# A change to a kernel

A Trainium2 kernel in raw Bass. Each change is traced through the code before it is run; then its result is given, and at the end why.

## The inputs

From the reference program:

~~~python
D_MODEL = 1024
BATCH = 1
SEQ = 512
DEPTH = 4
CHUNK = 64
QBLOCK = 128
ROPE_THETA = 10000.0
NORM_EPS = 1e-6
N_MIXERS = 3
A_HEADS = 8
A_QK_DIM = 64
A_V_DIM = 2 * A_QK_DIM
A_WIDTH = A_HEADS * A_V_DIM
A_QK_WIDTH = A_HEADS * 2 * A_QK_DIM
A_IN = 2 * A_QK_WIDTH + A_WIDTH + A_WIDTH
B_WIDTH = D_MODEL
B_CONV = 31
B_IN = 3 * B_WIDTH
C_HEADS = 8
C_NOPE = 128
C_ROPE = 64
C_QK = C_NOPE + C_ROPE
C_V = 128
C_Q_LORA = 256
C_KV_LORA = 128
C_WIDTH = C_HEADS * C_V
C_IN = C_Q_LORA + C_KV_LORA + C_ROPE + C_WIDTH
N_A = (DEPTH + 2) // 3
N_B = (DEPTH + 1) // 3
N_C = DEPTH // 3
DEPTH_2 = 2
GRID_W = 64
CTX_LEN = 256
N_EVEN = (DEPTH_2 + 1) // 2
N_ODD = DEPTH_2 // 2
EPS = 1e-6
CHUNK_2 = 128
D_A = D_MODEL
A_GROUPS = 8
A_GROUP_DIM = D_A // A_GROUPS
D_B = D_MODEL
HYENA_ORDER = 2
SHORT_CONV = 3
FILTER_EMB = 33
FILTER_BANDS = (FILTER_EMB - 1) // 2
FILTER_HIDDEN = 64
DECAY_TARGET = 1e-2
FAST_DECAY_PCT = 0.3
SLOW_DECAY_PCT = 1.5
HEAD_DIM = 128
N_HEADS = D_MODEL // HEAD_DIM
def setup_inputs(seed=0):
    out = dict(first_inputs(seed))
    for name, value in second_inputs(seed + 1).items():
        if name != "x":
            out[name + "_2"] = value
    return out
def setup_inputs(seed=0):
    import zlib
    import numpy as np
    out = dict(_drawn_inputs(seed))
    spreads = {}
    factors = {'b_b_in': 3.141,
     'b_conv_b': 2.937,
     'b_ln_b': 4.838,
     'c_norm_g': 4.516,
     'c_cq_norm_g': 7.579,
     'c_ckv_norm_g': 4.888,
     'c_q_norm_g': 6.356,
     'c_k_norm_g': 6.575,
     'gmlp_ln_g_2': 3.204,
     'gmlp_ln_b_2': 3.15,
     'gmlp_b_s_2': 193.39}
    for name, (base, spread) in spreads.items():
        noise = np.random.default_rng([zlib.crc32(name.encode()), seed]).standard_normal(out[name].shape)
        drawn = base * np.exp(spread * noise) if base else spread * noise
        out[name] = __import__('jax').numpy.asarray(drawn.astype(out[name].dtype))
    for name, factor in factors.items():
        out[name] = (out[name] * factor).astype(out[name].dtype)
    return out
~~~

## The kernel

This version passes the check below. Parts that the changes do not touch are left out, as marked.

~~~python
import math
from contextlib import ExitStack
import numpy as np
import concourse.bass as bass
from concourse import mybir
F32 = mybir.dt.float32
F32R = mybir.dt.float32r
BF16 = mybir.dt.bfloat16
ALU = mybir.AluOpType
ACT = mybir.ActivationFunctionType
AX = mybir.AxisListType
P = 128
D = 1024
KT = D // P
LAT = 512
# ... lines 16 to 19 left out
EPS = 1e-6
FAR = 1.0e30
LATENT = [(0, LAT)]
BOTH = [(0, LAT), (LAT, CTX)]
# ... lines 24 to 27 left out
CONV = 31
UP_COLS = 2 * 1536 + 2048
def layout(entries):
    at, out = 0, {}
# ... lines 32 to 35 left out
VEC, VEC_COLS = layout(
# ... lines 37 to 39 left out
    + [("n1", 2 * KT), ("n2", 2 * KT), ("g_ln_g", KT), ("g_ln_b", KT), ("h_conv_w", 72), ("h_conv_b", 24)]
# ... lines 41 to 48 stand in the diff
    def at(self, n):
        return n + self.base
class Uses:
    def __init__(self, bank=(0,) * 8, pairs=0, guard=(None, None), splits=0):
        self.bank, self.pairs, self.guard, self.splits = list(bank), pairs, list(guard), splits
# ... lines 54 to 57 left out
    def full(self, b, n=0):
        return n + (self.bank[b] + 2)
    def landed(self, n=0):
        return n * 16 + 16 * (self.pairs + 1)
    def add(self, banks, n=1):
# ... lines 63 to 70 left out
def loop(engine, n, body, first=0):
# ... lines 72 to 76 left out
class Core:
    def __init__(self, nc, ctx):
# ... lines 79 to 81 left out
        self.con = self.sb("con", CON_COLS)
        self.slot = [self.sb(f"slot{s}", SLOT) for s in range(2)]
# ... lines 84 to 89 stand in the diff
        self.high = [ctx.enter_context(nc.semaphore(f"slot_high{s}")) for s in range(2)]
        self.low = [ctx.enter_context(nc.semaphore(f"slot_low{s}")) for s in range(2)]
        self.landed = [ctx.enter_context(nc.semaphore(f"landed{s}")) for s in range(2)]
    def sb(self, name, width, ctx=None, rows=P, dt=F32, side="left"):
        self.places += 1
        return (ctx or self.ctx).enter_context(self.nc.sbuf_tensor(f"{name}_{self.places}", [rows, width], dt,
                                                                   side=side))
    def hold_slots(self, ctx, side):
        self.slot_high, self.slot_low = ([self.sb(f"slot_{n}{s}", SLOT, ctx, dt=F32R, side=side) for s in range(2)]
# ... lines 99 to 101 left out
    def named(self, name):
# ... lines 103 to 108 stand in the diff
        return self.con[rows, CON[name] + at:CON[name] + at + width]
    def end(self, uses, **counts):
        kept = uses[0]
        assert all(u.bank == kept.bank for u in uses), [u.bank for u in uses]
        self.uses = kept.copy()
        pairs = {u.pairs for u in uses if u.pairs != min(x.pairs for x in uses)} or {kept.pairs}
        self.uses.pairs = pairs.pop()
        self.uses.splits = max(u.splits for u in uses)
        self.uses.guard = next((u.guard for u in uses if u.pairs == self.uses.pairs), kept.guard)
        for name, n in counts.items():
            self.counts_of[name].base += n
# ... lines 120 to 131 left out
    def bank(self, s, t, r=0):
# ... lines 133 to 183 left out
    def each(self, k, engine, u, body, close=True):
# ... lines 185 to 202 left out
        at = slice(kt * self.stride + c, kt * self.stride + c + n)
# ... lines 204 to 206 left out
class Feed:
# ... lines 208 to 213 left out
    def scalar(self, k, act):
        made, high = k.named("tile_made"), k.named("tile_high")
        for y, place in enumerate(self.places):
# ... lines 217 to 220 left out
            act.activation(self.operand.tile(*place)[0], self.whole(y), ACT.Identity,
                           bias=self.shift(y) if self.shift else 0.0).then_inc(high.sem, 1)
    def vector(self, k, dve):
        made, high, low = k.named("tile_made"), k.named("tile_high"), k.named("tile_low")
        def build(y):
            if self.make and y < len(self.places):
                if y >= 4:
                    dve.wait_ge(low.sem, low.at(y - 3))
# ... lines 229 to 235 stand in the diff
            h, l = self.operand.tile(*place)
            if self.shift:
                ins = dve.scalar_tensor_tensor(l, self.whole(y), self.shift(y), h.bitcast(F32), ALU.add, ALU.subtract)
# ... lines 239 to 244 stand in the diff
        return dict(tile_high=n, tile_low=n, **({"tile_made": n} if self.make and not self.await_made else {}))
class SplitPairs(Pairs):
# ... lines 247 to 276 left out
    def take_low(self, k, dve, u, i, s):
# ... lines 278 to 332 left out
def halve_first(k, engine, u, split, phase, s):
    if s in phase.halved:
        return
    if split == "take_high":
        phase.take_high(k, engine, u, 0, s)
    else:
        phase.take_low(k, engine, u, 0, s)
# ... lines 340 to 345 left out
def drive(k, engine, u, split, work, begun=False, unrolled=False, follow=None):
    starts = []
    for phase, _ in work:
# ... lines 349 to 358 left out
    for p, (phase, _) in enumerate(work):
# ... lines 360 to 379 left out
class Norm:
# ... lines 381 to 395 stand in the diff
                    at = kt * TOK + c
                    act.wait_ge(normed.sem, normed.at(r * KT + kt + 1))
                    act.activation(k.H[:, at:at + n], k.H[:, at:at + n], ACT.Identity,
                                   bias=self.shift(r, kt)).then_inc(shifted.sem, 1)
        u.add([7 - r for r in range(n_r)])
    def tensor(self, k, pe, u):
        squares = k.named("squares")
        for r, (c, n) in enumerate(self.ranges):
            pe.wait_ge(k.drained[7 - r], u.free(7 - r))
            for kt in range(KT):
                pe.wait_ge(squares.sem, squares.at(r * KT + kt + 1))
                mm = pe.matmul(k.ps[7 - r][:, 0:n], k.c("mean"), k.H[:, kt * TOK + c:kt * TOK + c + n],
                               start=kt == 0, stop=kt == KT - 1)
# ... lines 409 to 422 stand in the diff
                dve.scalar_tensor_tensor(k.H[:, at:at + n], k.X[:, at:at + n], self.gain(r, kt),
                                         k.rstd[:, c:c + n], ALU.mult, ALU.mult).then_inc(normed.sem, 1)
        u.add([7 - r for r in range(len(self.ranges))])
    def await_all(self, k, engine):
        done = k.named("shifted" if self.shift else "normed")
# ... lines 428 to 434 stand in the diff
        self.operand, self.ranges, self.phase, self.summed, self.given = operand, ranges, phase, summed, given
        self.order = [(kt, r) for kt in range(KT) for r in range(len(ranges))]
        self.gain = gain
        self.feed = Feed(operand, [(kt, *ranges[r]) for kt, r in self.order], make=self.make,
                         shift=(lambda y: shift(self.order[y][1], self.order[y][0])) if shift else None)
    def make(self, y, dst):
        (kt, r), (_, c, n) = self.order[y], self.feed.places[y]
# ... lines 442 to 445 left out
    def full(self, u, r):
        return u.full(7 - r, -1 if self.summed else 0)
    def scalar(self, k, act, u):
        if not (self.summed or self.given):
            self.square(k, act)
        halve_first(k, act, u, "take_high", self.phase, 0)
        if not self.given:
            self.take_roots(k, act, u)
        halve_first(k, act, u, "take_high", self.phase, 1)
# ... lines 455 to 460 stand in the diff
            if y >= 4:
                act.wait_ge(added.sem, added.at(y - 3))
# ... lines 463 to 472 stand in the diff
        squares, added = k.named("squares"), k.named("square_added")
        for b in self.banks():
            pe.wait_ge(k.drained[b], u.free(b))
        for y, (kt, r) in enumerate(self.order):
            n = self.ranges[r][1]
            pe.wait_ge(squares.sem, squares.at(y + 1))
            mm = pe.matmul(k.ps[7 - r][:, 0:n], k.c("mean"), self.operand.ring[y % 4][:, 0:n],
                           start=kt == 0, stop=kt == KT - 1)
            if kt < KT - 1:
                mm.then_inc(added.sem, 1)
            else:
                mm.then_inc(k.filled[7 - r], 1)
# ... lines 485 to 518 stand in the diff
        self.operand, self.ranges, self.summed, self.given = ring, ranges, False, False
        self.order = [(kt, r) for kt in range(KT) for r in range(len(ranges))]
    def square_some(self, k, act, steps):
        squares, added = k.named("squares"), k.named("square_added")
        for y in steps:
            kt, r = self.order[y]
            c, n = self.ranges[r]
            if y >= 4:
                act.wait_ge(added.sem, added.at(self.added_by(y - 4)))
            act.activation(self.operand.ring[y % 4][:, 0:n], k.X[:, kt * TOK + c:kt * TOK + c + n], ACT.Square)\
               .then_inc(squares.sem, 1)
    def added_by(self, y):
        return sum(kt < KT - 1 for kt, _ in self.order[:y + 1])
    def add_some(self, k, pe, u, steps):
        squares, added = k.named("squares"), k.named("square_added")
        for y in steps:
# ... lines 535 to 538 left out
            pe.wait_ge(squares.sem, squares.at(y + 1))
            mm = pe.matmul(k.ps[7 - r][:, 0:n], k.c("mean"), self.operand.ring[y % 4][:, 0:n],
                           start=kt == 0, stop=kt == KT - 1)
            if kt < KT - 1:
                mm.then_inc(added.sem, 1)
            else:
# ... lines 545 to 551 stand in the diff
class TailSquares:
    def __init__(self, k, ctx, ring, phase):
        self.k, self.ring, self.phase = k, ring, phase
        self.sum = k.sb("square_sum", LAT, ctx)
        self.squared, self.added = k.named("tail_squared"), k.named("tail_added")
    def scalar(self, act):
        k, p = self.k, self.phase
# ... lines 559 to 564 stand in the diff
                act.activation(self.ring[f % 4][:, 0:LAT], k.X[:, f * TOK:f * TOK + LAT], ACT.Square)\
                   .then_inc(self.squared.sem, 1)
        return square
    def pool(self, pool):
        for f in range(1, 6):
            pool.wait_ge(self.squared.sem, self.squared.at(f + 1))
            if f > 1:
                pool.wait_ge(self.added.sem, self.added.at(f - 1))
            pool.tensor_tensor(self.sum[:, :], self.ring[0][:, 0:LAT] if f == 1 else self.sum[:, :],
                               self.ring[f % 4][:, 0:LAT], ALU.add).then_inc(self.added.sem, 1)
    def tensor(self, pe, u):
        k = self.k
        pe.wait_ge(k.drained[7], u.free(7))
        pe.wait_ge(self.added.sem, self.added.at(5))
# ... lines 579 to 583 left out
    def counts(self):
        return dict(tail_squared=KT, tail_added=5)
class Conditioning:
    def __init__(self, k, ctx, w, lit_rows, tiles, plan, fetch_at=None, raw=None, first=False, after=None, junk=None,
                 queue=""):
        self.k, self.weight, self.tiles, self.plan = k, w["mod"], list(tiles), plan
        self.fetch_at, self.after = fetch_at, after
# ... lines 591 to 598 left out
        self.cond_in, self.lit, self.lit_stored, self.spread, self.summed = (k.named(n) for n in (
            queue + "cond_landed", "cond_lit", "cond_stored", "mod_spread", "mod_summed"))
# ... lines 601 to 604 left out
    def load(self, sp, fetch):
        for n, tile in enumerate(self.tiles):
            if n >= self.RAW:
                sp.wait_ge(self.summed.sem, self.summed.at(n - self.RAW + 1))
# ... lines 609 to 619 left out
    def sum_tile(self, dve, n):
# ... lines 621 to 627 left out
        for kind in self.kinds[n]:
# ... lines 629 to 631 left out
            dve.tensor_tensor_reduce(raw if last else self.junk, raw, self.cond[:, kind * D:(kind + 1) * D], 1.0,
                                     k.v("mod_b", self.tiles[n]), ALU.mult, ALU.add, k.mod[:, at:at + 1])\
               .then_inc(self.summed.sem if last else self.spread.sem, 1)
    def beside(self, dve, body, steps, held=False):
        def turn(u, i, s):
            if held and (i, s) == (0, 0):
                dve.wait_ge(self.summed.sem, self.summed.at(sum(self.plan[:steps[0, 0]])))
# ... lines 639 to 644 left out
            if self.after and step == len(self.plan) - 1:
                dve.wait_ge(self.summed.sem, self.summed.at(len(self.tiles)))
                self.after(dve)
        return turn
    def vector(self, dve, u, phase, add, follow):
# ... lines 650 to 661 left out
        if self.after:
            dve.wait_ge(self.summed.sem, self.summed.at(done))
            self.after(dve)
        add(start, 1, 1)
    def counts(self):
        n = len(self.tiles)
        counts = {self.queue + "cond_landed": 16, "mod_spread": sum(map(len, self.kinds)) - n, "mod_summed": n}
        counts.update({f"{self.queue}mod_landed{x}": 16 * len(range(x, n, self.RAW)) for x in range(self.RAW)})
        return dict(counts, cond_lit=1, cond_stored=16) if self.first else counts
# ... lines 671 to 673 left out
        at = (layer * 48 + (8 + 24 * which)) * 2 + kind
# ... lines 675 to 713 left out
        self.value, self.causal, self.out, self.neg_lam, self.ssq = value, causal, out, neg_lam, ssq
# ... lines 715 to 927 left out
    def counts(self):
        counts = dict(head_staged0=4 * self.staged_by, head_staged1=4 * self.staged_by, least_found=32, scores_made=32 * self.per, scores_taken=32 * self.per, inverse_ready=32,
                    probs_ready=32 if self.maps == 2 or self.wide else 0, mix_step=32 if self.maps == 2 or self.wide else 0,
                    output_squared=32 if self.ssq is not None else 0, masks_in0=16 * len(self.masks[0]), masks_in1=16 * len(self.masks[1]))
        return {name: n for name, n in counts.items() if n}
def stage_a(k, w, j, lambda_init, first, follow, lit):
    out = SplitPairs(w[f"a_out{j}"], 0, 2)
    with ExitStack() as keep:
        V = k.sb("a_value", 4 * D, keep)
        G = k.sb("a_gate", KT * LAT, keep)
        ssq = k.sb("a_ssq", 32, keep)
# ... lines 939 to 996 left out
def evacuate_tiles(k, act, dst, phase, func, bias=None):
# ... lines 998 to 1008 left out
    steps = k.named("lambda_steps")
    squared, added, paired, rotated = (k.named(n) for n in (
        "head_squared", "head_added", "squares_paired", "heads_rotated"))
    mean, root, inverse, inv_high, inv_low = (k.named(n) for n in (
        "head_mean_ready", "head_root", "head_inverse", "inverse_high", "inverse_low"))
# ... lines 1014 to 1025 left out
        sums, rstd = k.root[:, 0:LAT], k.rstd[:, 0:LAT]
# ... lines 1027 to 1149 left out
            def invert(g):
                dve.wait_ge(root.sem, root.at(g + 1))
                dve.reciprocal(rstd, sums).then_inc(inverse.sem, 1)
                dve.wait_ge(inverse.sem, inverse.at(g + 1))
                dve.sem_inc(k.drained[7], 1)
# ... lines 1155 to 1186 left out
    k.end(u, loaded=16, lambda_dots=4, lambda_exps=1, lambda_steps=1, head_squared=16, squares_paired=8, head_added=6,
          heads_rotated=16, rope_products=32, head_mean_ready=2, head_root=2, head_inverse=2, inverse_high=2, inverse_low=2,
          head_tables=32, spread_high=1, heads_scaled=2, **norm.counts())
class Residual:
    def __init__(self, phase, scale=None):
        self.phase, self.scale = phase, scale
# ... lines 1193 to 1208 left out
        add, p = self.body(k, dve), self.phase
# ... lines 1210 to 1247 left out
        self.scale_vector, self.scale_scalar = scale_vector, scale_scalar
        self.feed = Feed(operand, [(h, 0, LAT) for h in range(N_HEAD)], make=self.make,
                         await_made=self.await_made)
# ... lines 1251 to 1262 left out
        k, dve, b, at = self.k, self.dve, 4 + h % 4, slice(h * LAT, (h + 1) * LAT)
# ... lines 1264 to 1284 left out
def output_a(k, w, j, lambda_init, O, ssq, total, G, out, follow, side):
    steps, root, scaled, scaled_too = (k.named(n) for n in ("sub_steps", "sub_root", "sub_scaled", "sub_scaled_too"))
# ... lines 1287 to 1290 left out
    def scale_vector(dve, h):
        for place, factor in places(h, (0, 1)):
            ins = dve.tensor_scalar(place, place, factor, None, ALU.mult)
        ins.then_inc(scaled.sem, 1)
    def scale_scalar(act, h):
        for place, factor in places(h, (2, 3)):
            ins = act.activation(place, place, ACT.Copy, scale=factor)
        ins.then_inc(scaled_too.sem, 1)
    def first_vector(dve):
        first, spread = total[:, 0:64:2], total[:, 1:64:2]
        dve.scalar_tensor_tensor(spread, first, EPS, first, ALU.mult, ALU.mult).then_inc(steps.sem, 1)
        dve.wait_ge(steps.sem, steps.at(1))
        dve.scalar_tensor_tensor(ssq[:, :], ssq[:, :], 1 / P, spread, ALU.mult, ALU.add).then_inc(steps.sem, 1)
        dve.wait_ge(root.sem, root.at(1))
        dve.reciprocal(ssq[:, :], ssq[:, :]).then_inc(steps.sem, 1)
        dve.wait_ge(steps.sem, steps.at(3))
        dve.tensor_scalar(ssq[:, :], ssq[:, :], 1.0 - lambda_init, None, ALU.mult).then_inc(steps.sem, 1)
        dve.wait_ge(steps.sem, steps.at(4))
        for h in range(4):
            scale_vector(dve, h)
    def first_scalar(act):
        act.wait_ge(steps.sem, steps.at(2))
        act.activation(ssq[:, :], ssq[:, :], ACT.Sqrt).then_inc(root.sem, 1)
        act.wait_ge(steps.sem, steps.at(4))
        for h in range(4):
            scale_scalar(act, h)
    def ready(pe, h):
        pe.wait_ge(scaled.sem, scaled.at(h + 1))
        pe.wait_ge(scaled_too.sem, scaled_too.at(h + 1))
    project_heads_split(k, O, k.v(f"a_sub{j}"), G, Residual(out), first_vector, first_scalar, ready, follow,
                        (scale_vector, scale_scalar), side, sub_steps=4, sub_root=1, sub_scaled=8, sub_scaled_too=8)
def project_heads_split(k, O, gain, G, res, first_vector=None, first_scalar=None, ready=lambda e, h: None, follow=None,
                        scale=(None, None), side=None, **counts):
    u = [k.uses.copy() for _ in range(4)]
    with ExitStack() as ctx:
        op = Operand(k, ctx, LAT)
        turn = SplitTurn(k, O, op, gain, G, *scale)
        tail = TailSquares(k, ctx, op.ring, res.phase) if follow else None
        mod = side(ctx) if side else None
# ... lines 1330 to 1387 left out
def project_b(k, w, G, CV, first, follow):
    pad, stride, mine = CONV - 1, LAT + CONV - 1, 23
    taps, steps = CONV - mine, mine + 2
# ... lines 1391 to 1394 left out
    with ExitStack() as ctx:
# ... lines 1396 to 1434 left out
        def _(act):
# ... lines 1436 to 1438 left out
            def sigmoid(x, i, s):
# ... lines 1440 to 1443 left out
                for n in range(taps):
                    ins = act.activation(diag[f % 2][:, n * P:(n + 1) * P], k.c("ident"), ACT.Copy,
                                         scale=k.v("b_conv_w", f * CONV + mine + n))
# ... lines 1447 to 1456 left out
        def _(dve):
# ... lines 1458 to 1463 left out
            def convolve(x, i, s):
# ... lines 1465 to 1476 left out
                def done(n):
                    dve.wait_ge(step.sem, step.at(f * steps + n))
# ... lines 1479 to 1495 left out
            drive(k, dve, u[3], "take_low", [(gates[0], None), (ab, convolve), (gates[1], None)], True, True, follow)
            close_taps(u[3])
# ... lines 1498 to 1505 stand in the diff
        op = Operand(k, ctx, LAT)
        tail = TailSquares(k, ctx, op.ring, out)
        mod = Conditioning(k, ctx, w, lit, range(6, 12), (1, 2, 2, 1), 4)
# ... lines 1509 to 1517 left out
        def _(pe):
            for b in (7, 6):
                pe.wait_ge(k.drained[b], u[1].free(b))
                for kt in range(KT):
                    if b == 6:
                        pe.wait_ge(squares.sem, squares.at(kt + 1))
                    mm = pe.matmul(k.ps[b][:, :], k.c("mean"), CV[:, tile[kt]] if b == 7 else op.ring[kt % 4],
                                   start=kt == 0, stop=kt == KT - 1)
                    if b == 6 and kt < KT - 1:
                        mm.then_inc(added.sem, 1)
# ... lines 1528 to 1536 left out
        def make(kt, dst):
            dve = feed.dve
            dve.wait_ge(active.sem, active.at(kt + 1))
            return dve.tensor_tensor(dst, CV[:, tile[kt]], G[:, tile[kt]], ALU.mult)
        feed = Feed(op, [(kt, 0, LAT) for kt in range(KT)], make=make)
        @block.scalar
        def _(act):
            for kt in range(KT):
                act.wait_ge(centred.sem, centred.at(kt + 1))
                if kt >= 4:
# ... lines 1547 to 1554 stand in the diff
                act.activation(CV[:, tile[kt]], CV[:, tile[kt]], ACT.Silu, bias=k.v("b_ln_b", kt))\
                   .then_inc(active.sem, 1)
            feed.scalar(k, act)
            u[2].add([6, 7])
            drive(k, act, u[2], "take_high", [(out, tail.scalar(act))], True, follow=follow)
            u[2].add([7])
        @block.vector
        def _(dve):
            dve.wait_ge(k.filled[7], u[3].full(7))
            for kt in range(KT):
# ... lines 1565 to 1575 stand in the diff
                                         ALU.mult, ALU.mult).then_inc(scaled.sem, 1)
            halve_first(k, dve, u[3], "take_low", out, 1)
            u[3].add([6, 7])
            feed.dve = dve
# ... lines 1580 to 1586 stand in the diff
    with ExitStack() as keep:
        G = k.sb("c_gate", KT * LAT, keep)
        KR = k.sb("c_krope", LAT, keep)
        with ExitStack() as up:
            low, weights = ([k.sb(f"{name}_{n}", width, up, dt=F32R, side="right") for n in ("high", "low")]
                            for name, width in (("c_low", 3 * LAT), ("c_up", 2 * SLOT)))
            project_low(k, w, KR, G, low, weights, first)
            V = k.sb("c_value", 4 * D, keep)
# ... lines 1595 to 1619 left out
        project_heads_split(k, O, None, G, Residual(out), follow=follow,
                            side=lambda ctx: Conditioning(k, ctx, w, lit, range(12, 18), (1, 2, 2, 1), 4, V))
def project_low(k, w, KR, G, low_halves, up_halves, low):
    gate = SplitPairs(w["c_in"], 2, 2)
    pieces = [(x * SLOT, min(SLOT, UP_COLS - x * SLOT)) for x in range(3)]
    squared, root, inverse, normed = (k.named(n) for n in ("low_squared", "low_root", "low_inverse", "low_normed"))
# ... lines 1626 to 1628 left out
    with ExitStack() as ctx:
# ... lines 1630 to 1632 left out
        stats = [k.root[:, 0:LAT], k.rstd[:, 0:LAT]]
# ... lines 1634 to 1729 left out
    k.end(u, low_squared=3, low_root=2, low_inverse=2, low_normed=3, low_mean=2, low_high=3, low_low=3,
          up_landed0=32, up_landed1=16, up_high=3, up_low=3, **norm.counts())
# ... lines 1732 to 1746 left out
    squared, added, paired, scaled, rotated = (k.named(n) for n in (
        "head_squared", "head_added", "squares_paired", "rope_key_scaled", "heads_rotated"))
    mean, root, inverse, inv_high, inv_low = (k.named(n) for n in (
        "head_mean_ready", "head_root", "head_inverse", "inverse_high", "inverse_low"))
# ... lines 1751 to 1765 left out
        sums, rstd = k.root[:, 0:LAT], k.rstd[:, 0:LAT]
# ... lines 1767 to 1927 left out
                dve.tensor_scalar(sums, k.ps[7][:, :], k.con[:, CON["inv_n"]:CON["inv_n"] + 1], EPS, ALU.mult, ALU.add)\
                   .then_inc(mean.sem, 1)
            def invert(g):
                dve.wait_ge(root.sem, root.at(g + 1))
                dve.reciprocal(rstd, sums).then_inc(inverse.sem, 1)
                dve.wait_ge(inverse.sem, inverse.at(g + 1))
                dve.sem_inc(k.drained[7], 1)
# ... lines 1935 to 1977 left out
    k.end(u, head_squared=21, head_added=17, squares_paired=2, rope_key_scaled=1, heads_rotated=5, rope_products=9,
          head_mean_ready=2, head_root=2, head_inverse=2, inverse_high=2, inverse_low=2, head_tables=32, spread_high=1,
          heads_scaled=1)
# ... lines 1981 to 1984 left out
def modulated_split(k, operand, mod, gain, layer, which, ranges, phase, summed=False, given=False):
# ... lines 1986 to 1994 left out
    R, most, mod = len(ranges), FF_PARTS[0][1], k.mod
# ... lines 1996 to 2079 left out
    k.end(u, hidden_high=total, hidden_low=2 * R + total, **norm.counts(),
          **(cond.counts() if cond else {}))
def gmlp(k, w, mod, gain, Y, op, first, follow):
# ... lines 2083 to 2086 left out
    loaded, moments, spread_, root, inverse, hat, rows, mixed = (k.named(n) for n in (
        "loaded", "v_moments", "v_spread", "root_ready", "rstd_ready", "v_normed", "row_term", "mix_step"))
    gated = k.named("gated_by_pool")
    u = [k.uses.copy() for _ in range(4)]
    with ExitStack() as ctx:
        V = k.sb("g_v", tiles * D, ctx)
        ws, bs, T = (k.sb(n, D, ctx) for n in ("g_ws", "g_bs", "g_rows"))
        stats = k.sb("g_stats", 2 * 6 * tiles, ctx)
# ... lines 2095 to 2221 left out
    counts = norm.counts()
    counts.update(root_ready=1, rstd_ready=1)
    k.end(u, gated_by_pool=8, loaded=32, v_moments=3 * tiles, v_spread=1, v_normed=tiles, **counts)
def project_half(k, phase, source, op, scale, follow, mod=None):
    res = Residual(phase, scale)
    feed = Feed(op, [(kt, c, n) for kt in range(KT) for c, n in BOTH], source=source)
# ... lines 2228 to 2258 left out
def short_conv(k, w, z, x12, op, begun):
    parts = [(begun, z, 0), (SplitPairs(w["e_rest"], 8, 4, ranges=BOTH), x12, KT)]
    mid, side = k.named("middle_tap"), k.named("left_tap")
    u = [k.uses.copy() for _ in range(4)]
    with k.nc.Block() as block:
# ... lines 2264 to 2272 left out
        def _(act):
            work = []
            for phase, dst, first in parts:
                def middle(x, i, s, phase=phase, dst=dst, first=first):
                    for t in range(2):
                        for r, (c, n) in enumerate(BOTH):
                            b, f = phase.bank(s, t, r), i * 4 + (2 * s + t)
                            act.wait_ge(k.filled[b], x.full(b, i))
                            act.activation(cols(dst, f * TOK + c, n), k.ps[b][:, 0:n], ACT.Identity,
                                           bias=k.v("h_conv_b", f + first), scale=k.v("h_conv_w", f + (first + 24)))\
# ... lines 2283 to 2287 left out
        def _(dve):
            work = []
            for phase, dst, first in parts:
                def sides(x, i, s, phase=phase, dst=dst, first=first):
                    for t in range(2):
                        for r, (c, n) in enumerate(BOTH):
# ... lines 2294 to 2300 left out
                            dve.wait_ge(side.sem, side.at(done))
# ... lines 2302 to 2306 left out
    k.end(u, middle_tap=48, left_tap=48)
def dft_width(n):
    return n * n // 4 // P
def filter_spectra(k, w, spectra, norms, gain, following):
# ... lines 2311 to 2325 left out
    with ExitStack() as ctx:
# ... lines 2327 to 2331 left out
        h0, h1, S = ([k.sb(f"f_{s}{x}", 4 * BANK, ctx) for x in range(2)] for s in ("forward", "backward", "sum"))
# ... lines 2333 to 2336 left out
        stats = Statistics(Ring(out[0]), BOTH)
# ... lines 2338 to 2362 left out
        def _(pe):
# ... lines 2364 to 2389 left out
            def turn_sums(x):
# ... lines 2391 to 2393 left out
                for j in range(4):
                    mm = pe.matmul(k.ps[3][:, 4 * x + j:4 * x + j + 1], sums[x % 2][0:1, j * P:(j + 1) * P],
                                   k.c("length", 1, 0 if items[x][0] == LAT else 1, slice(0, 1)), start=True, stop=True)
                if x == len(items) - 1:
                    mm.then_inc(k.filled[3], 1)
# ... lines 2399 to 2404 stand in the diff
                        if g:
# ... lines 2406 to 2425 left out
        def _(dve):
            done = 0
            for layer in range(2):
# ... lines 2429 to 2444 left out
                       .then_inc(step.sem, 1)
# ... lines 2446 to 2452 stand in the diff
                first, second = h0[x % 2], h1[x % 2]
# ... lines 2454 to 2502 left out
            for x in range(len(items)):
# ... lines 2504 to 2507 left out
                    pair_taps(x + 1)
# ... lines 2509 to 2515 stand in the diff
            close(u[1])
        @block.scalar
        def _(act):
            for layer in range(2):
                stats.square_some(k, act, range(12) if layer == 0 else range(12, 16))
# ... lines 2521 to 2547 left out
    k.end(u, loaded=48, tables_loaded=80, spectrum_stored0=16 * (g // 2), spectrum_stored1=16 * (g // 2), angle_step=12,
          sine_ready=2, whole_turns=2, taps_ready=2 * tap_at[-1], taps_absolute=2 * tap_at[-1], taps_larger=tap_at[-1], first_tap_cleared=len(items),
          **stats.counts(), rows_padded=2, cos_full=g, cos_free=g, sin_full=g, sin_free=g, odd_copied=2 * g, spectrum_made=g)
def long_conv(k, w, place, spectra, norms, follow):
# ... lines 2552 to 2564 left out
    loaded, pair_full, pair_free, copied, product, ready, scaled, skipped, out_ready = (k.named(s) for s in (
# ... lines 2566 to 2802 left out
def odd_layer(k, w, mod, gain, first, follow):
    out = SplitPairs(w["q_out"], 0, 2)
    with ExitStack() as keep:
        V = k.sb("q_value", (TOK // P) * 256, keep)
# ... lines 2807 to 3021 left out
            def invert(g):
                dve.wait_ge(root.sem, root.at(g + 1))
                dve.reciprocal(k.rstd[:, 0:width[g]], k.root[:, 0:width[g]]).then_inc(inverse.sem, 1)
                dve.wait_ge(inverse.sem, inverse.at(g + 1))
                dve.sem_inc(k.drained[7], 1)
                if g == 0:
                    dve.sem_inc(k.drained[0], 1)
# ... lines 3029 to 3080 left out
def normed_out(k, out):
# ... lines 3082 to 3084 left out
    with k.nc.Block() as block:
# ... lines 3086 to 3095 left out
        def _(sp):
            for half in range(2):
                normed = k.named("normed")
                sp.wait_ge(normed.sem, normed.at(4 * (half + 1)))
# ... lines 3100 to 3137 left out
def constants():
    con = np.zeros((P, CON_COLS), np.float32)
    p = np.arange(P)
    def put(name, table):
        con[:table.shape[0], CON[name]:CON[name] + table.shape[1]] = table
# ... lines 3143 to 3155 left out
    put("one_row", one_row)
    four_rows = np.zeros((P, 12 + P))
    four_rows[p, 12 + p // 32] = 1
    put("four_rows", four_rows)
    two_rows = np.zeros((P, 4 + P))
    two_rows[p, 4 + p // 64] = 1
    put("two_rows", two_rows)
# ... lines 3163 to 3168 stand in the diff
    out = np.zeros((P, n * P), np.float32)
# ... lines 3170 to 3195 left out
def host_layout(i):
# ... lines 3197 to 3201 left out
    def put(name, table):
        vec[:, VEC[name]:VEC[name] + table.shape[1]] = table
# ... lines 3204 to 3223 left out
    put("c_qr", np.tile(i["c_q_norm_g"][0][P:].reshape(2, 32).T, (4, 1)))
# ... lines 3225 to 3232 left out
    for c in "qk":
        put(f"{c}_g", np.tile(i[f"attn_{c}_g_2"][0].reshape(2, 64).T, (2, 1)))
# ... lines 3235 to 3301 left out
def build(nc, w, out):
    with ExitStack() as ctx:
        k = Core(nc, ctx)
        load_constants(k, w)
        lit = nc.dram_tensor("cond_lit", (P, 2 * D), F32, kind="Internal").ap()
        heads = [SplitPairs(w[f"a_in{j}"], 0, 4) for j in range(2)]
        gates, latents = SplitPairs(w["b_in_g"], 0, 1), SplitPairs(w["c_in"], 0, 1)
        with ExitStack() as slots:
            k.hold_slots(slots, "right")
            stage_a(k, w, 0, 0.8 - 0.6 * math.exp(0.0), heads[0], gates, lit)
            stage_b(k, w, gates, latents, lit)
            stage_c(k, w, latents, heads[1], lit)
            stage_a(k, w, 1, 0.8 - 0.6 * math.exp(-0.9), heads[1], None, lit)
        second_block(k, w, lit)
        final_norm(k, out)
# ... lines 3317 to 3327 left out
~~~

## The check

Each version is built for the chip and then run in the instruction-level simulator with its race detector on. The run must end, and the outputs must be finite and agree with the reference within bounds. A version can fail by a data race, a semaphore race, a deadlock, NaN or inf, wrong values, a read of memory that it has not written, or a refusal by the build. The simulator fills memory that was never written with NaN and refuses most reads of bytes that still belong to an earlier tile.

## Change 1, to the kernel above

~~~diff
--- before.py
+++ after.py
@@ -41,8 +41,9 @@
     + [("h_skip", 16), ("q_g", 2), ("k_g", 2), ("final", KT), ("f_b1", 1), ("f_b2", 1), ("f_freq", 2)]
     + [("mod_b", 96)]
 )
+LOG_SCALE = 2.0 ** -44
 CON, CON_COLS = layout([("ones", P), ("mean", P), ("ident", P), ("rot64", P), ("rot128", P), ("one_row", 31 + P),
-                        ("four_rows", 12 + P), ("two_rows", 4 + P), ("inv_n", 1), ("length", 2)])
+                        ("four_rows", 12 + P), ("two_rows", 4 + P), ("inv_n", 1), ("eps", 1), ("unscale", 1), ("length", 2)])
 class Signal:
     def __init__(self, sem):
         self.sem, self.base = sem, 0
@@ -84,6 +85,7 @@
         self.mod = self.sb("mod", 192)
         self.root = self.sb("root", TOK)
         self.rstd = self.sb("rstd", TOK)
+        self.warm, self.warmed = self.sb("warm", 16), 0
         self.ps = [ctx.enter_context(nc.psum_tensor(f"bank{b}", [P, BANK], F32)) for b in range(8)]
         self.filled = [ctx.enter_context(nc.semaphore(f"filled{b}")) for b in range(8)]
         self.drained = [ctx.enter_context(nc.semaphore(f"drained{b}")) for b in range(8)]
@@ -103,6 +105,9 @@
         if name not in self.counts_of:
             self.counts_of[name] = Signal(self.ctx.enter_context(self.nc.semaphore(name)))
         return self.counts_of[name]
+    def warm_log(self, act):
+        act.activation(self.warm[:, self.warmed:self.warmed + 1], self.c("eps", 1), ACT.Ln)
+        self.warmed += 1
     def v(self, name, j=0, rows=slice(None)):
         return cols(self.vec, j + VEC[name], 1, rows)
     def c(self, name, width=P, at=0, rows=slice(None)):
@@ -229,7 +234,7 @@
                 ins = self.make(y, self.whole(y))
                 if not self.await_made:
                     ins.then_inc(made.sem, 1)
-        for y in range(3):
+        for y in range(2):
             build(y)
         for y, place in enumerate(self.places):
             dve.wait_ge(high.sem, high.at(y + 1))
@@ -239,6 +244,8 @@
             else:
                 ins = dve.tensor_tensor(l, self.whole(y), h.bitcast(F32), ALU.subtract)
             ins.then_inc(low.sem, 1)
+            if y == 0:
+                build(2)
             build(y + 3)
     def counts(self):
         n = len(self.places)
@@ -381,15 +388,20 @@
     def __init__(self, ranges, gain, shift=None):
         self.ranges, self.gain, self.shift = ranges, gain, shift
     def scalar(self, k, act, u):
-        squares, root, shifted, normed = (k.named(n) for n in ("squares", "root_ready", "shifted", "normed"))
+        squares, inverse, shifted, normed = (k.named(n) for n in ("squares", "rstd_ready", "shifted", "normed"))
+        k.warm_log(act)
         n_r = len(self.ranges)
         for r, (c, n) in enumerate(self.ranges):
             for kt in range(KT):
                 at = kt * TOK + c
                 act.activation(k.H[:, at:at + n], k.X[:, at:at + n], ACT.Square).then_inc(squares.sem, 1)
         for r, (c, n) in enumerate(self.ranges):
+            act.wait_ge(k.filled[7 - r], u.full(7 - r))
+            act.activation(k.root[:, c:c + n], k.ps[7 - r][:, 0:n], ACT.Ln, bias=k.c("eps", 1),
+                           scale=LOG_SCALE).then_inc(k.drained[7 - r], 1)
             act.wait_ge(k.drained[7 - r], u.full(7 - r))
-            act.activation(k.root[:, c:c + n], k.rstd[:, c:c + n], ACT.Sqrt).then_inc(root.sem, 1)
+            act.activation(k.rstd[:, c:c + n], k.root[:, c:c + n], ACT.Exp, bias=k.c("unscale", 1),
+                           scale=-0.5).then_inc(inverse.sem, 1)
         if self.shift:
             for r, (c, n) in enumerate(self.ranges):
                 for kt in range(KT):
@@ -409,14 +421,8 @@
             mm.then_inc(k.filled[7 - r], 1)
         u.add([7 - r for r in range(len(self.ranges))])
     def vector(self, k, dve, u):
-        root, inverse, normed = (k.named(n) for n in ("root_ready", "rstd_ready", "normed"))
+        inverse, normed = (k.named(n) for n in ("rstd_ready", "normed"))
         for r, (c, n) in enumerate(self.ranges):
-            dve.wait_ge(k.filled[7 - r], u.full(7 - r))
-            dve.tensor_scalar(k.rstd[:, c:c + n], k.ps[7 - r][:, 0:n], EPS, None, ALU.add)\
-               .then_inc(k.drained[7 - r], 1)
-        for r, (c, n) in enumerate(self.ranges):
-            dve.wait_ge(root.sem, root.at(r + 1))
-            dve.reciprocal(k.rstd[:, c:c + n], k.root[:, c:c + n]).then_inc(inverse.sem, 1)
             dve.wait_ge(inverse.sem, inverse.at(r + 1))
             for kt in range(KT):
                 at = kt * TOK + c
@@ -428,7 +434,7 @@
         engine.wait_ge(done.sem, done.at(KT * len(self.ranges)))
     def counts(self):
         n = KT * len(self.ranges)
-        return dict(squares=n, root_ready=len(self.ranges), rstd_ready=len(self.ranges), normed=n,
+        return dict(squares=n, rstd_ready=len(self.ranges), normed=n,
                     **({"shifted": n} if self.shift else {}))
 class SplitNorm:
     def __init__(self, operand, ranges, gain, shift=None, phase=None, summed=False, given=False):
@@ -455,6 +461,7 @@
         self.feed.scalar(k, act)
         u.add(self.banks())
     def square(self, k, act):
+        k.warm_log(act)
         squares, added = k.named("squares"), k.named("square_added")
         for y, (kt, r) in enumerate(self.order):
             c, n = self.ranges[r]
@@ -463,10 +470,15 @@
             act.activation(self.operand.ring[y % 4][:, 0:n], k.X[:, kt * TOK + c:kt * TOK + c + n], ACT.Square)\
                .then_inc(squares.sem, 1)
     def take_roots(self, k, act, u):
-        root = k.named("root_ready")
+        inverse = k.named("rstd_ready")
+        for r, (c, n) in enumerate(self.ranges):
+            act.wait_ge(k.filled[7 - r], self.full(u, r))
+            act.activation(k.root[:, c:c + n], k.ps[7 - r][:, 0:n], ACT.Ln, bias=k.c("eps", 1),
+                           scale=LOG_SCALE).then_inc(k.drained[7 - r], 1)
         for r, (c, n) in enumerate(self.ranges):
             act.wait_ge(k.drained[7 - r], self.full(u, r))
-            act.activation(k.root[:, c:c + n], k.rstd[:, c:c + n], ACT.Sqrt).then_inc(root.sem, 1)
+            act.activation(k.rstd[:, c:c + n], k.root[:, c:c + n], ACT.Exp, bias=k.c("unscale", 1),
+                           scale=-0.5).then_inc(inverse.sem, 1)
     def tensor(self, k, pe, u):
         if self.summed or self.given:
             return
@@ -485,34 +497,21 @@
         u.add(self.banks())
     def vector(self, k, dve, u):
         self.k, self.dve = k, dve
-        if not self.given:
-            self.take_means(k, dve, u)
         halve_first(k, dve, u, "take_low", self.phase, 0)
         if not self.given:
-            self.invert(k, dve)
-        if not (self.summed or self.given):
-            halve_first(k, dve, u, "take_low", self.phase, 1)
+            self.await_inverse(k, dve)
         self.feed.vector(k, dve)
-        if self.summed or self.given:
-            halve_first(k, dve, u, "take_low", self.phase, 1)
+        halve_first(k, dve, u, "take_low", self.phase, 1)
         u.add(self.banks())
-    def take_means(self, k, dve, u):
-        for r, (c, n) in enumerate(self.ranges):
-            dve.wait_ge(k.filled[7 - r], self.full(u, r))
-            dve.tensor_scalar(k.rstd[:, c:c + n], k.ps[7 - r][:, 0:n], EPS, None, ALU.add)\
-               .then_inc(k.drained[7 - r], 1)
-    def invert(self, k, dve):
-        root, inverse = k.named("root_ready"), k.named("rstd_ready")
-        for r, (c, n) in enumerate(self.ranges):
-            dve.wait_ge(root.sem, root.at(r + 1))
-            dve.reciprocal(k.rstd[:, c:c + n], k.root[:, c:c + n]).then_inc(inverse.sem, 1)
+    def await_inverse(self, k, dve):
+        inverse = k.named("rstd_ready")
         dve.wait_ge(inverse.sem, inverse.at(len(self.ranges)))
     def ready(self, k, pe):
         low = k.named("tile_low")
         return lambda kt: pe.wait_ge(low.sem, low.at((kt + 1) * len(self.ranges)))
     def counts(self):
         n, r = len(self.order), len(self.ranges)
-        return dict(**self.feed.counts(), **({} if self.given else dict(root_ready=r, rstd_ready=r)),
+        return dict(**self.feed.counts(), **({} if self.given else dict(rstd_ready=r)),
                     **({} if self.summed or self.given else dict(squares=n, square_added=n - r)))
 class Statistics(SplitNorm):
     def __init__(self, ring, ranges):
@@ -545,7 +544,7 @@
                 mm.then_inc(k.filled[7 - r], 1)
     def counts(self):
         n, r = len(self.order), len(self.ranges)
-        return dict(root_ready=r, rstd_ready=r, squares=n, square_added=n - r)
+        return dict(rstd_ready=r, squares=n, square_added=n - r)
 class Ring:
     def __init__(self, tile):
         self.ring = [tile[:, x * BANK:(x + 1) * BANK] for x in range(4)]
@@ -559,6 +558,8 @@
         def square(u, i, s):
             for t in range(2):
                 b, f = p.bank(s, t), 4 * i + 2 * s + t
+                if f == 0:
+                    k.warm_log(act)
                 act.wait_ge(k.drained[b], u.full(b, i))
                 if f >= 4:
                     act.wait_ge(self.added.sem, self.added.at(max(f - 4, 1)))
@@ -1498,8 +1499,8 @@
     k.end(u, pad_zeroed=3, conv_step=KT * steps, tap_made=KT, glu_ready=KT, **norm.counts())
 def output_b(k, w, G, CV, out, follow, lit):
     res = Residual(out)
-    centred, squares, added, root, inverse, scaled, active = (k.named(n) for n in (
-        "centred", "squares", "square_added", "root_ready", "rstd_ready", "normed", "activated"))
+    centred, squares, added, inverse, scaled, active = (k.named(n) for n in (
+        "centred", "squares", "square_added", "rstd_ready", "normed", "activated"))
     tile = [slice(kt * LAT, (kt + 1) * LAT) for kt in range(KT)]
     u = [k.uses.copy() for _ in range(4)]
     with ExitStack() as ctx:
@@ -1547,8 +1548,12 @@
                     act.wait_ge(added.sem, added.at(kt - 3))
                 act.activation(op.ring[kt % 4], CV[:, tile[kt]], ACT.Square).then_inc(squares.sem, 1)
             halve_first(k, act, u[2], "take_high", out, 0)
+            act.wait_ge(k.filled[6], u[2].full(6))
+            act.activation(k.root[:, 0:LAT], k.ps[6][:, :], ACT.Ln, bias=k.c("eps", 1),
+                           scale=LOG_SCALE).then_inc(k.drained[6], 1)
             act.wait_ge(k.drained[6], u[2].full(6))
-            act.activation(k.root[:, 0:LAT], k.rstd[:, 0:LAT], ACT.Sqrt).then_inc(root.sem, 1)
+            act.activation(k.rstd[:, 0:LAT], k.root[:, 0:LAT], ACT.Exp, bias=k.c("unscale", 1),
+                           scale=-0.5).then_inc(inverse.sem, 1)
             halve_first(k, act, u[2], "take_high", out, 1)
             for kt in range(KT):
                 act.wait_ge(scaled.sem, scaled.at(kt + 1))
@@ -1565,11 +1570,7 @@
                 dve.tensor_tensor(CV[:, tile[kt]], CV[:, tile[kt]], k.ps[7][:, :], ALU.subtract).then_inc(centred.sem, 1)
             dve.wait_ge(centred.sem, centred.at(KT))
             dve.sem_inc(k.drained[7], 1)
-            dve.wait_ge(k.filled[6], u[3].full(6))
-            dve.tensor_scalar(k.rstd[:, 0:LAT], k.ps[6][:, :], EPS, None, ALU.add).then_inc(k.drained[6], 1)
             halve_first(k, dve, u[3], "take_low", out, 0)
-            dve.wait_ge(root.sem, root.at(1))
-            dve.reciprocal(k.rstd[:, 0:LAT], k.root[:, 0:LAT]).then_inc(inverse.sem, 1)
             dve.wait_ge(inverse.sem, inverse.at(1))
             for kt in range(KT):
                 dve.scalar_tensor_tensor(CV[:, tile[kt]], CV[:, tile[kt]], k.v("b_ln_g", kt), k.rstd[:, 0:LAT],
@@ -1580,7 +1581,7 @@
             feed.vector(k, dve)
             mod.vector(dve, u[3], out, res.body(k, dve), follow)
             u[3].add([7])
-    k.end(u, **tail.counts(), **mod.counts(), centred=KT, squares=KT, square_added=KT - 1, root_ready=1, rstd_ready=1, normed=KT, activated=KT,
+    k.end(u, **tail.counts(), **mod.counts(), centred=KT, squares=KT, square_added=KT - 1, rstd_ready=1, normed=KT, activated=KT,
           **feed.counts())
 def stage_c(k, w, first, follow, lit):
     out = SplitPairs(w["c_out"], 0, 2)
@@ -2399,6 +2400,9 @@
             def transform(x):
                 n, H = items[x][0], tiles[x] // 2
                 pe.wait_ge(taps_in.sem, taps_in.at(2 * tap_at[x + 1]))
+                if x == 0:
+                    for b in (7, 6):
+                        pe.wait_ge(k.drained[b], u[0].full(b))
                 for f in range(H):
                     g = tap_at[x] // 2 + f
                     for kind, (src, full, free) in enumerate(((S, cos_full, cos_free), (h1, sin_full, sin_free))):
@@ -2446,7 +2450,6 @@
                 done += 1
                 dve.wait_ge(step.sem, step.at(done))
                 dve.tensor_scalar(angle[0:64, :], angle[0:64, :], PI, -PI, ALU.min, ALU.max).then_inc(turns.sem, 1)
-            stats.take_means(k, dve, u[1])
             dve.wait_ge(tables_in.sem, tables_in.at(80))
             def take_taps(x):
                 n, o, half = items[x]
@@ -2509,7 +2512,7 @@
                 fold(x)
                 if x == 0:
                     gains(k, dve, gain, 0, 0, (0, 1))
-                    stats.invert(k, dve)
+                    stats.await_inverse(k, dve)
             dve.wait_ge(k.filled[3], u[1].full(3, 2))
             dve.reciprocal(norms[LAT][:, :], k.ps[3][:, 0:16])
             dve.reciprocal(norms[CTX][:, :], k.ps[3][:, 16:32]).then_inc(k.drained[3], 1)
@@ -3163,6 +3166,8 @@
     rows = np.full((P, 1), 1 / P)
     rows[8:16] = rows[24] = 1 / 64
     put("inv_n", rows)
+    put("eps", np.full((P, 1), EPS * LOG_SCALE))
+    put("unscale", np.full((P, 1), 0.5 * math.log(LOG_SCALE)))
     put("length", np.tile(np.array([[LAT, CTX]]), (P, 1)))
     return con
 def spread(groups, n):
~~~

### Trace

1. Hunks in the diff's order.
 - `LOG_SCALE`, and CON gains the one-column entries `eps` and `unscale` before `length`.
 - `warm`: an SBUF tile of 16 fp32 columns, with counter `warmed`.
 - `warm_log`: a Ln on ScalarE from `c("eps", 1)` into one column of `warm`.
 - `Feed.vector`: `build(2)` moves behind the first low half.
 - `Norm`: ScalarE does Ln from banks 7-r into `k.root` and Exp into `k.rstd`; VectorE loses its add and reciprocal; `root_ready` goes.
 - `SplitNorm`: the same, with `invert` replaced by `await_inverse`, and the second `take_low` always after the feed.
 - `Statistics`: counts only. `TailSquares`: `warm_log` at f == 0.
 - `output_b`: the same exchange on bank 6.
 - `filter_spectra`: PE waits `drained[7]` and `drained[6]` before the first transform; `take_means` goes; `await_inverse` comes.
 - `constants`: two `put` lines.

2. Arithmetic. Ln receives `LOG_SCALE*m + EPS*LOG_SCALE`, so root = ln(m+EPS) + ln S with S = 2^-44. Exp receives -0.5·root + 0.5·ln S, the value `put("unscale", ...)` stores. The ln S terms cancel and leave (m+EPS)^-0.5. The smallest argument is 1e-6 × 5.7e-14 = 5.7e-20, a normal fp32, so Ln gives about -44 even for m = 0. No inf arises. A log rounding near 44 costs a few 1e-6 relative, and the Trainium skill's activation page puts exp at up to 165 ULP, about 2e-5. The order of magnitude is small for a norm.

3. Operands. Bias is a [128,1] fp32 SBUF column, scale an immediate, input PSUM fp32, output SBUF. ScalarE may read PSUM and takes a per-partition bias. `c(name, width, at)` gives `con[rows, CON[name] + at:CON[name] + at + width]`, for `c("eps", 1)` one column. `length` moves by two columns but is looked up through CON on both sides. Legal.

4. Who writes `con` before `warm_log`? It is now the first instruction of `Norm.scalar`. `load_constants` runs first in `build`; its body is left out. In the printed code `Norm.tensor` reads `k.c("mean")` after waits on `drained` and `squares` only, so no constant-specific wait is printed there either. Whether `load_constants` closes behind its DMA cannot be shown from these lines. This remains a small open risk.

5. Does `warmed` exceed 16? The calls are one per `Norm.scalar`, one per `square` of a SplitNorm that is neither summed nor given, and one per TailSquares at f == 0. `Statistics.square_some` does not call it. The printed tails are those of `output_a`, `output_b` and stage c; further ones may stand in left-out lines. A count of about eight is plausible. Each call takes its own column and none is read, so no WAW arises. SBUF grows by 64 + 8 bytes; the total cannot be formed.

6. Norm's handshake. With bank count b, PE finishes and `filled[7]` reaches `u.full` = b+2. ScalarE now waits for that, reads bank 7 and increments `drained[7]` to b+2. Next is `act.wait_ge(k.drained[7 - r], u.full(7 - r))`, so Exp reads `root` only after Ln completed. The wait is real: issue order alone would not give it. With two ranges, both Ln run first, then both Exp, on separate columns. PE's writes of this norm to the banks are complete by the `filled` wait, so none of them conflicts with ScalarE's read; PE's next norm on the bank waits `drained` first.

7. VectorE's side: `dve.wait_ge(inverse.sem, inverse.at(r + 1))` precedes each read of `rstd`. ScalarE increments `rstd_ready` once per range, so r=0 meets 1 and r=1 meets 2. `counts()` gives `len(ranges)`. Does H suffer? Squares were written to H by ScalarE and read by PE; VectorE overwrites H after `rstd_ready`, which follows `filled`, which follows PE's last read. Closed for range r by its own filled wait.

8. Later users of `root` and `rstd` in the same functions: `project_a` writes `sums` = `k.root` and reciprocates into `rstd` on VectorE. ScalarE's Exp read of root is finished when VectorE passed `rstd_ready`. The other direction, ScalarE's Exp overwriting an `rstd` that VectorE still reads, needs an earlier use without a boundary. The printed norms open their functions, after the preceding `nc.Block()`, so none is seen.

9. SplitNorm. Squares sit in `operand.ring[y % 4]`; the feed's `make` may overwrite those slots. Formerly `invert` held VectorE; now `await_inverse` waits for all ranges, each behind `filled`, each behind PE's final matmul. When `summed`, `self.full` is `u.full(7 - r, -1)` = b+1, used for `filled` and `drained` alike, and ScalarE already used that expression with its own `u`. Closed.

10. Moved `take_low` of slot 1. Does the feed need it? `feed.vector` waits `tile_high`, which `feed.scalar` raises after both `take_high` calls on ScalarE. Those depend on landed slots. The summed and given paths already ran feed before slot 1, and the operand tiles are addressed by place without a PE release in the printed lines. No cycle appears.

11. Feed loop. First trip: build(0), build(1); y=0 waits `tile_high` 1, which needs only `made` 1; the low half follows, then build(2), build(3). y=1 then calls build(4), waiting low ≥ 1, already issued. Last trip y = n-1: build is guarded by `y < len(self.places)`. Every index is built once and in the old order, so `tile_made` counts agree. The delayed build(2) is before y=2's need. Closed.

12. `output_b`. PE ends bank 6, ScalarE waits `filled[6]`, Ln raises `drained[6]`, ScalarE waits it, Exp fills `rstd`, VectorE waits `inverse.at(1)`. VectorE meanwhile no longer touches bank 6. Its bank 7 reads end earlier, since the squares need `centred`. Old `root_ready=1` disappears with its only increment.

13. `root_ready` in `gmlp`: it keeps a name, use and count of 1. The override `rstd_ready=1` over `norm.counts()` agrees with a given norm, whose counts hold neither. No remaining printed norm increments `root_ready`, so its base stays consistent.

14. `filter_spectra`. Removing `take_means` removed the VectorE order between the bank 7 and 6 reads and the taps that gate `transform(0)`. The new `pe.wait_ge(k.drained[b], u[0].full(b))` restores it. The value is right only if PE's `u[0]` has not been added to: `add_some` prints no `add`, and VectorE's `close(u[1])` comes at the end. With b the wait is b+2, exactly what Ln raises.

15. Could that wait hang? ScalarE's `take_roots` must precede anything in ScalarE's stream that needs `transform(0)`. Those lines (2521 to 2547) are left out. VectorE's `await_inverse` at x == 0 needs the roots there as `invert` did. Nothing printed closes a cycle. An earlier PE write of banks 7 or 6 between statistics and transform is also unseen.

16. Weighing. The riskiest new accesses are ScalarE's reads of banks 7 and 6 in `filter_spectra`, closed by PE's wait on `drained` before `transform(0)`, and Exp's write of `rstd`, closed by `rstd_ready`. The open points are the order of ScalarE's stream there (a hang if wrong) and the first `con` read (a race if wrong). No certain fault was found; the forecast is that the version passes.

Verdict before the run: it passes the check (chance of passing: 80 in 100).

### Result

The version passed the check. It also gave the right result on a Trainium2 chip.

## Why change 1 passed

A near version failed with a data race:

~~~text
PsumBankConflict: PSUM bank conflict (core 0): PE WRITE(bank6) and the earlier Activation READ(bank6) both use PSUM bank 6, partitions 0-31, and nothing orders them: the earlier instruction is Activation instruction #911 and engine PE is only synchronized with Activation instructions through #909.
Prior Instruction I-11638 : ACT Activation wait:S[filled6]>=107 out=[dt.float32@root_7_set+512:[[768, 128], [1, 256]]] in=[dt.float32@bank6_set:[[512, 128], [1, 256]], dt.float32@con_3_set+1072:[[1075, 128], [1, 1]], 1, 0] func=ActivationFunctionType.Ln  update:S[drained6]++1
[cut]
~~~

From that version to this one (the hunks that bear on the fault; 7 others are left out):

~~~diff
--- before.py
+++ after.py
@@ -2392,4 +2401,7 @@
                 n, H = items[x][0], tiles[x] // 2
                 pe.wait_ge(taps_in.sem, taps_in.at(2 * tap_at[x + 1]))
+                if x == 0:
+                    for b in (7, 6):
+                        pe.wait_ge(k.drained[b], u[0].full(b))
                 for f in range(H):
                     g = tap_at[x] // 2 + f
~~~

The easiest place to break was `filter_spectra`. Before the change, VectorE read the statistics out of banks 7 and 6 in `take_means`, ahead of `take_taps` in its own stream. PE's `pe.wait_ge(taps_in.sem, taps_in.at(2 * tap_at[x + 1]))` likely covered those reads; the lines that raise it are left out. The change moves the reads to ScalarE's Ln, so that wait need not cover them.

What holds it is `if x == 0: for b in (7, 6): pe.wait_ge(k.drained[b], u[0].full(b))`. Each Ln in `take_roots` ends with `.then_inc(k.drained[7 - r], 1)`, an increment on the reading instruction itself.

The near version lacks this wait. Its message names I-11638, an ACT Ln on bank 6 with `wait:S[filled6]>=107`, writing 256 columns of root from column 512. That fits r = 1 over `BOTH`, likely `Statistics`. PE was synchronized only through Activation #909, and the read is #911. The writing PE instruction is cut; it is likely a matmul in `transform(0)`.

The rule comes from the message and from the Trainium skill's PSUM page: two engines on one bank and quadrant must be ordered.

The trace in hindsight. The forecast was right. Step 14 decided it: it saw that removing `take_means` took an order away and that the `drained` wait restores it, at b+2 for both banks.

Step 6 is false: "both Ln run first, then both Exp". `Norm.scalar` does Ln and Exp in one loop over the ranges, so the order is Ln, Exp for r = 0, then Ln, Exp for r = 1; two loops stand only in `take_roots`. Its conclusion holds.

Steps 4, 5, 8, 13 and 15 rest partly on left-out lines: `load_constants`, the number of `warm_log` calls, block boundaries, whether gmlp's norm is given, and ScalarE's stream in `filter_spectra`. The pass settles the `warm` width, and in the simulator the first `con` read and the possible hang; the chip run gave right values.

To carry over. When a PSUM read moves from one engine to another, find which wait of the bank's next writer covered the old reader, and check that a wait now covers the new reader's completion before that bank is written again.
